# Two-layer transformer trunk with mixed attention and sixteen routed experts

A Trainium2 kernel in Tile, and a series of changes to it. Each change is traced through the code, then its result is given.

Each of two layers runs mixers over 256 rows, a layer norm, a top-two router over sixteen experts, the expert loop and a second layer norm. Weights stream through `raw` tiles of tag `L` (15 slots), and `pump` splits each half, except the plain halves that `part` marks, into a high and a low part on the scalar and vector engines for the matmuls. Tensor-engine instructions run in program order under `manual_schedule`; the other engines are ordered by the dependences that the scheduler derives from tile reads and writes. PSUM is divided into four working banks of tag `g` and four accumulators of tag `acc`. Experts take up to 64 rows each, and a conditional block, `overflow`, adds the rows beyond that.

## The inputs

The reference program's inputs, by name, type and shape:

~~~text
x: float32 [1, 256, 1024]
mem: float32 [1, 256, 1024]
positions: int32 [1, 256]
w_in: float32 [2, 1024, 8192]
lambda_q1: float32 [2, 64]
lambda_k1: float32 [2, 64]
lambda_q2: float32 [2, 64]
lambda_k2: float32 [2, 64]
diff_subln_g: float32 [2, 128]
conv_w: float32 [2, 3, 512]
w_mem_kv: float32 [2, 1024, 1024]
w_br_attn: float32 [2, 1024, 1024]
w_br_conv: float32 [2, 512, 1024]
w_br_mem: float32 [2, 512, 1024]
w_out: float32 [2, 1024, 1024]
ln1_g: float32 [2, 1024]
ln1_b: float32 [2, 1024]
ln2_g: float32 [2, 1024]
ln2_b: float32 [2, 1024]
w_router: float32 [1024, 16]
router_bias: float32 [16]
w_exp_gate: float32 [2, 16, 1024, 512]
w_exp_up: float32 [2, 16, 1024, 512]
w_exp_down: float32 [2, 16, 512, 1024]
~~~

## The kernel

This version passes the check below. Parts that the changes do not touch are left out, as marked.

~~~python
import math
from contextlib import ExitStack, nullcontext
import numpy as np
import concourse.bass as bass
import concourse.tile as tile
from concourse import mybir
from concourse.bass import ds
from concourse._compat import with_exitstack
F32 = mybir.dt.float32
F32R = mybir.dt.float32r
BF = mybir.dt.bfloat16
I32 = mybir.dt.int32
AF = mybir.ActivationFunctionType
OP = mybir.AluOpType
AX = mybir.AxisListType
PE = mybir.EngineType.PE
D = 1024
S = 256
DEPTH = 2
H = 8
KD = D // 128
E = 16
EG = 4
CAP = 64
FF = 512
ALPHA = (2 * DEPTH) ** 0.25
EPS = 1e-5
NEG = -1.0e30
LAM = [0.8 - 0.6 * math.exp(-0.3 * l) for l in range(DEPTH)]
TWO_PI = 2.0 * math.pi
C1 = 6.28125
C2 = float(np.float32(math.floor((TWO_PI - C1) * 2 ** 20) / 2 ** 20))
C3 = float(np.float32(TWO_PI - C1 - C2))
MAGIC = 12582912.0
REV = (0, 0, 0, 1)
WARM = 20
WARM2 = 0
FILL = 20700
MTE = 14
IFE = 15
MAN = None
PU = 3
PG = 3
PH = 1
PA = 1
PC = 1
PD = 1
NU = 5
BETWEEN = 3
AHEAD = 8
MORE = 3
STEADY = 9
HL_BUFS = 6
S_BUFS = 12
X_BUFS = 3
L_BUFS = 15
@with_exitstack
def trunk(ctx: ExitStack, tc: tile.TileContext, x, mem, positions, w_in, lq1, lk1, lq2, lk2, subln, conv_w,
          w_kv, w_ba, w_bc, w_bm, w_out, ln1_g, ln1_b, ln2_g, ln2_b, w_router, r_bias, w_eg, w_eu, w_ed,
          cst, out):
    nc = tc.nc
    const = ctx.enter_context(tc.tile_pool(name="const", bufs=1))
    sb = ctx.enter_context(tc.tile_pool(name="sb", bufs=1))
    ps = ctx.enter_context(tc.tile_pool(name="ps", bufs=1, space=bass.MemoryType.PSUM))
    ctx.enter_context(tc.manual_schedule(engines={PE}))
    def bank(shape, tag="g", dtype=F32):
        return ps.tile(shape, dtype, name="ps_" + tag, tag=tag, bufs=4)
    def big(shape, dtype, name):
        return sb.tile(shape, dtype, name=name, tag="L", bufs=L_BUFS)
    def small(shape, dtype, name):
        return sb.tile(shape, dtype, name=name, tag="S", bufs=S_BUFS)
    def other(shape, dtype, name):
        return sb.tile(shape, dtype, name=name, tag="X", bufs=X_BUFS)
    def row_bcast(src, n):
        return bass.AP(tensor=src.tensor, offset=src.offset, ap=[[0, 128], [1, n]])
    def ws(w, c0):
        return [((slice(0, 8),), w[:, c0:c0 + 256].rearrange("(k p) n -> p k n", p=128))], (8, 256)
    def mv(w, r0, c0):
        return [((slice(0, 4),), w[r0:r0 + 512, c0:c0 + 512].rearrange("(k p) n -> p k n", p=128))], (4, 512)
    def part(w):
        return [mv(w, 0, 0), mv(w, 512, 0) + (True,)]
    def rows(w, r0):
        return [((slice(0, 2),), w[r0:r0 + 256, :].rearrange("(k p) n -> p k n", p=128))], (2, 1024)
    plan = []
    def plan_mem(l):
        plan.extend([ws(w_kv[l], 0), ws(w_kv[l], 256), mv(w_kv[l], 0, 512), mv(w_kv[l], 512, 512)])
    for l in range(DEPTH):
        wi = w_in[l]
        plan_mem(l)
# ... lines 90 to 116 left out
    def fetch():
        i = state["fetched"]
        if i >= len(plan):
            return
        state["fetched"] = i + 1
        parts, (a, b) = plan[i][:2]
        t = sb.tile([128, a, b], F32, name="raw", tag="L", bufs=L_BUFS)
        for (sl,), src in parts:
            nc.sync.dma_start(t[:, sl, :], src)
        raws[i] = t
    def ahead(n=None):
        if n is not None:
            state["ahead"] = n
        while state["fetched"] < min(len(plan), state["taken"] + state["ahead"]):
            fetch()
    def after(ins):
        return tc.issue_after(ins.ins) if ins is not None else nullcontext()
    halves, ready = [], []
    def pump(n=1):
        while n > 0:
            if not halves:
                i = state["taken"]
                if i == len(plan):
                    return
                state["taken"] = i + 1
                raw = raws.pop(i)
                a, b = plan[i][1]
                for h in range(2):
                    if (a, b) == (8, 256):
                        halves.append((raw[:, :, h * 128:(h + 1) * 128], [128, 8, 128], False))
                    else:
                        halves.append((raw[:, h * (a // 2):(h + 1) * (a // 2), :], [128, a // 2, b],
                                       h == 1 and len(plan[i]) > 2))
            src, shape, _ = halves.pop(0)
            hi = sb.tile(shape, F32R, name="hi", tag="hi", bufs=HL_BUFS)
            lo = sb.tile(shape, F32R, name="lo", tag="lo", bufs=HL_BUFS)
            with after(state.get("act")):
                nc.scalar.activation(hi, src, AF.Copy)
            with after(state.get("dve")):
                nc.vector.tensor_tensor(lo, src, hi.bitcast(F32), op=OP.subtract)
            ready.append((hi, lo))
            n -= 1
            if halves and halves[0][2]:
                ready.append(halves.pop()[0])
            if not halves:
                ahead()
    def use():
        if not ready:
            pump()
        return ready.pop(0)
    def take():
        return use(), use()
    def split(hi, lo, src, scale=None):
        if scale is None:
            return (nc.scalar.activation(hi, src, AF.Copy),
                    nc.vector.tensor_tensor(lo, src, hi.bitcast(F32), op=OP.subtract))
        nc.scalar.activation(hi, src, AF.Copy, scale=scale)
        nc.vector.scalar_tensor_tensor(lo, src, scale, hi.bitcast(F32), op0=OP.mult, op1=OP.subtract)
    mm = nc.tensor.matmul
    def ws_block(dst, w, act, k0=0, n=8):
        (wh, wl), (ah, al) = w, act
        for k in range(n):
            mm(dst, wh[:, k0 + k, :], ah[:, k, :], start=(k == 0), stop=False)
            mm(dst, wh[:, k0 + k, :], al[:, k, :], start=False, stop=False)
        for k in range(n):
            mm(dst, wl[:, k0 + k, :], ah[:, k, :], start=False, stop=(k == n - 1))
    ones = const.tile([128, 128], F32, name="ones")
    jp = const.tile([128, 128], I32, name="jp")
    nc.gpsimd.iota(jp, pattern=[[1, 128]], base=0, channel_multiplier=-1)
    mts = {}
    def load_mem(l, eng):
        mt = big([128, 2, D], F32, "mt")
        for t in range(2):
            eng.dma_start(mt[:, t, :], mem[0, t * 128:(t + 1) * 128, :])
        mts[l] = mt
# ... lines 192 to 200 left out
    cc = const.tile([128, 2], F32, name="cc")
# ... lines 202 to 204 left out
    for a, n in ((subln, DEPTH), (conv_w.rearrange("l i (b p) -> (l i b) p", p=128), 12 * DEPTH),
                 (ln1_g.rearrange("l (k p) -> (l k) p", p=128), KD * DEPTH),
                 (ln1_b.rearrange("l (k p) -> (l k) p", p=128), KD * DEPTH),
                 (lq1, 1), (lk1, 1), (lq2, 1), (lk2, 1)):
        src = a if n > 1 else bass.AP(tensor=a.tensor, offset=a.offset, ap=[[128, 1], [1, 128]])
        nc.gpsimd.dma_start(prow[r0:r0 + n, :], src)
        r0 += n
    wr_raw = small([128, KD, E], F32, "wr_raw")
    nc.gpsimd.dma_start(wr_raw, w_router.rearrange("(k p) e -> p k e", p=128))
    rb = const.tile([128, E], F32, name="rb")
    nc.gpsimd.dma_start(rb, row_bcast(r_bias, E))
    i64 = const.tile([128, CAP], F32, name="i64")
    nc.gpsimd.iota(i64, pattern=[[1, CAP]], base=1, channel_multiplier=0, allow_small_or_imprecise_dtypes=True)
    dec16 = const.tile([128, E], F32, name="dec16")
    nc.gpsimd.iota(dec16, pattern=[[-1, E]], base=E, channel_multiplier=0, allow_small_or_imprecise_dtypes=True)
    ident = const.tile([128, 128], F32, name="ident")
    nc.vector.tensor_scalar(ident, jp, 0.0, None, op0=OP.is_equal)
    identb = const.tile([128, 128], BF, name="identb")
    nc.vector.tensor_copy(identb, ident)
    before = const.tile([128, 128], BF, name="before")
    nc.vector.tensor_scalar(before, jp, 0.0, None, op0=OP.is_gt)
    cmask = const.tile([128, 128], F32, name="cmask")
    nc.vector.tensor_scalar(cmask, jp, 0.0, NEG, op0=OP.is_gt, op1=OP.mult)
    onesb = const.tile([128, 128], BF, name="onesb")
    nc.vector.memset(onesb, 1.0)
    nc.gpsimd.memset(ones, 1.0)
    mhalf = const.tile([128, 4], F32, name="mhalf")
    nc.gpsimd.memset(mhalf, -0.5)
    cmask2 = cmask[:, None, :].to_broadcast([128, 2, 128])
    def transposed(src):
        th, tl = big([128, KD, S], F32R, "th"), big([128, KD, S], F32R, "tl")
        for k in range(0, KD, 2):
            b = bank([128, 2, S])
            for a in range(2):
                for t in range(2):
                    nc.tensor.transpose(b[:, a, t * 128:(t + 1) * 128],
                                        src[:, t, (k + a) * 128:(k + a + 1) * 128], ident)
            state["last"] = split(th[:, k:k + 2, :], tl[:, k:k + 2, :], b)
        return th, tl
    def gain_shift(g, b):
        gb = big([128, 2, D], F32, "gb")
        nc.gpsimd.dma_start(gb[:, 0, :], row_bcast(g, D))
        nc.gpsimd.dma_start(gb[:, 1, :], row_bcast(b, D))
        return gb
    def rsqrt(v):
        nc.gpsimd.tensor_scalar(v, v, EPS, None, op0=OP.add)
        nc.gpsimd.tensor_tensor(v, v, mhalf[:, 0:1], op=OP.pow)
    def residual(xt, acc, st, t):
        sm = sb.tile([128, 2], F32, name="rsum", bufs=2)
        nm, rstd = st[:, 0, t:t + 1], st[:, 1, t:t + 1]
        for c in range(2):
            v = xt[:, t, c * 512:(c + 1) * 512]
            nc.vector.scalar_tensor_tensor(v, v, ALPHA, acc[c], op0=OP.mult, op1=OP.add, accum_out=sm[:, c:c + 1])
        nc.vector.tensor_scalar(nm, sm[:, 0:1], sm[:, 1:2], -1.0 / D, op0=OP.add, op1=OP.mult)
        sq = small([128, D], BF, "sqx")
        nc.scalar.activation(sq, xt[:, t, :], AF.Square, bias=nm, accum_out=rstd)
        nc.gpsimd.tensor_scalar(rstd, rstd, 1.0 / D, EPS, op0=OP.mult, op1=OP.add)
        nc.gpsimd.tensor_tensor(rstd, rstd, mhalf[:, 0:1], op=OP.pow)
    def normalise(dst, src, st, gb, t, step=D):
        nc.vector.scalar_tensor_tensor(dst[:, t, :], src[:, t, :], st[:, 0, t:t + 1], gb[:, 0, :],
                                       op0=OP.add, op1=OP.mult)
        for c in range(0, D, step):
            v, b = dst[:, t, c:c + step], gb[:, 1, c:c + step]
            nc.vector.scalar_tensor_tensor(v, v, st[:, 1, t:t + 1], b, op0=OP.mult, op1=OP.add)
    kv = {}
    def mem_units(l):
        act = mT.pop(l)
        km = [small([128, 2, S], F32, "km") for _ in range(2)]
        vm = [small([128, 512], F32, "vm") for _ in range(2)]
        kv[l] = km, vm
        for j in range(2):
            b = bank([128, 2, S])
            w = take()
            for i in range(2):
                ws_block(b[:, i, :], w[i], act)
                yield 2600
            nc.scalar.activation(km[j], b, AF.Copy)
        yield from mv_units(act, vm)
    def mv_units(act, dsts):
        ah, al = act
        b = [bank([128, 512]) for _ in range(2)]
        for i in range(2):
            w = take()
            for h in range(2):
                wh, wl = w[h]
                for a, ww in ((ah, wh), (al, wh), (ah, wl)):
                    for kk in range(2):
                        k = 4 * i + 2 * h + kk
                        for t in range(2):
                            mm(b[t], a[:, k, t * 128:(t + 1) * 128], ww[:, kk, :],
                               start=(k == 0 and a is ah and ww is wh),
                               stop=(k == KD - 1 and ww is wl))
                yield 2600
        for t in range(2):
            nc.scalar.activation(dsts[t], b[t], AF.Copy)
    mT = {0: transposed(mts.pop(0))}
    state["act"], state["dve"] = state["last"]
    units = mem_units(0)
    for _ in range(NU):
        next(units)
    state["act"] = state["dve"] = None
    xT = transposed(xt)
    for _ in units:
        pass
# ... lines 309 to 313 left out
    for name, quarter in (("sin", 0.0), ("cos", 0.25)):
        n = small([128, S], F32, "n")
        nc.vector.tensor_scalar(n, ang, 1.0 / TWO_PI, quarter, op0=OP.mult, op1=OP.add)
        nc.vector.tensor_scalar(n, n, MAGIC, None, op0=OP.add)
        nc.vector.tensor_scalar(n, n, MAGIC, None, op0=OP.subtract)
        r = small([128, S], F32, "r")
        nc.vector.scalar_tensor_tensor(r, n, -C1, ang, op0=OP.mult, op1=OP.add)
        nc.vector.scalar_tensor_tensor(r, n, -C2, r, op0=OP.mult, op1=OP.add)
        nc.vector.scalar_tensor_tensor(r, n, -C3, r, op0=OP.mult, op1=OP.add)
        if quarter:
            nc.vector.tensor_scalar(r, r, math.pi / 2, None, op0=OP.add)
# ... lines 325 to 329 left out
        tab = const.tile([128, S], F32, name=name)
# ... lines 331 to 338 left out
    def columns():
        b = bank([128, 62])
        nc.tensor.transpose(b, prow, ident[0:62, 0:62])
        pcol = const.tile([128, 62], F32, name="pcol")
        nc.vector.tensor_copy(pcol, b)
        lpr = const.tile([128, 2], F32, name="lpr")
# ... lines 345 to 348 left out
        for l in range(DEPTH):
            wg, wb = const.tile([128, KD, E], F32, name=f"wr{l}"), small([128, KD, E], F32, "wb")
# ... lines 351 to 355 left out
        par["subs"] = const.tile([128, DEPTH], F32, name="subs")
# ... lines 357 to 359 left out
    def sums(lpr, wbs):
        lexp = const.tile([128, 2, DEPTH], F32, name="lexp")
# ... lines 362 to 365 left out
        nlam = par["nlam"] = const.tile([128, DEPTH], F32, name="nlam")
# ... lines 367 to 371 left out
        wsum = par["wsum"] = const.tile([128, DEPTH, E], F32, name="wsum")
        nc.scalar.activation(wsum, b[:, 0], AF.Copy)
        bw = par["bw"] = const.tile([128, DEPTH, E], F32, name="bw")
        nc.vector.tensor_tensor(bw, b[:, 1], rb[:, None, :].to_broadcast([128, DEPTH, E]), op=OP.add)
    def proj(l, xT, qk, vt, br, late2):
        def one():
            b = bank([128, 2, S])
            w = take()
            for i in range(2):
                ws_block(b[:, i, :], w[i], xT)
                yield 2600
            return b
# ... lines 384 to 423 left out
    def softmax_parts(b, width, scale, n=2):
        st = sb.tile([128, 3, 2], F32, name="smm", bufs=4)
        nc.vector.tensor_reduce(st[:, 0, :n], b, axis=AX.X, op=OP.max)
        nc.vector.tensor_scalar(st[:, 0, :n], st[:, 0, :n], -scale, None, op0=OP.mult)
        p = small([128, n, width], F32, "p")
        for c in range(n):
            nc.scalar.activation(p[:, c, :], b[:, c, :], AF.Exp, scale=scale, bias=st[:, 0, c:c + 1],
                                 accum_out=st[:, 1, c:c + 1])
        nc.vector.reciprocal(st[:, 2, :n], st[:, 1, :n])
        return p, st[:, 2, :]
    def attention(l, p, qk, vt, yT, fill, values):
# ... lines 435 to 437 left out
        for h in range(2):
            st = sb.tile([128, 3, 2, 2], F32, name="sm", bufs=4)
# ... lines 440 to 487 left out
        ss = sb.tile([128, 2, 2], F32, name="ss", bufs=2)
# ... lines 489 to 536 left out
    def mixers(l, xT, done):
# ... lines 538 to 540 left out
        def late():
            yT.extend([big([128, KD, S], F32R, "yh"), big([128, KD, S], F32R, "yl")])
        def late2():
            if "c" in br:
                return
            ch, cl = big([128, KD, S], F32R, "ch"), big([128, KD, S], F32R, "cl")
            br["c"] = ch[:, 0:4, :], cl[:, 0:4, :]
            br["m"] = ch[:, 4:8, :], cl[:, 4:8, :]
        gen = proj(l, xT, qk, vt, br, late2)
        def fill(ns):
            while ns > 0:
                try:
                    ns -= next(gen)
                except StopIteration:
                    return
        def values(i):
            while (i, "v") not in qk:
                next(gen)
# ... lines 559 to 631 left out
        return acc
    def turn(xt, t, copies):
        rT = []
        for k in range(0, KD, 4):
# ... lines 636 to 639 left out
            if copies[k // 4]:
                nc.vector.tensor_copy(r, b)
            else:
                nc.scalar.activation(r, b, AF.Copy)
            rT.append(r)
        return rT
    def scores(l, rT, lt, t):
        b = bank([E, 128])
        for k in range(KD):
            mm(b, wr[l][:, k, :], rT[k // 4][:, k % 4, :], start=(k == 0), stop=(k == KD - 1))
        return nc.scalar.activation(lt[:, t * 128:(t + 1) * 128], b, AF.Copy)
    def route(l, lt, st):
        def rt(shape, name, dtype=F32):
            return sb.tile(shape, dtype, name=name)
        nm, rstd = st[:, 0, :], st[:, 1, :]
        b2 = bank([128, 2, E])
        for t in range(2):
            nc.tensor.transpose(b2[:, t, :], lt[:, t * 128:(t + 1) * 128], ident[0:E, 0:E])
        warm(WARM)
        sh = [128, 2, E]
        v = nc.vector
        lg, l2, key, asb, gw = rt(sh, "lg"), rt(sh, "l2"), rt(sh, "key"), rt(sh, "asb", BF), rt(sh, "gw")
        og = rt([128, 2, 4], "og")
        mx = rt([128, 6, 2], "mx")
        col = lambda i, t: mx[:, i, t:t + 1]
        T = range(2)
        for t in T:
            v.scalar_tensor_tensor(lg[:, t], par["wsum"][:, l, :], nm[:, t:t + 1], b2[:, t, :], op0=OP.mult, op1=OP.add)
        for t in T:
            v.scalar_tensor_tensor(lg[:, t], lg[:, t], rstd[:, t:t + 1], par["bw"][:, l, :], op0=OP.mult, op1=OP.add)
        oh = [rt(sh, f"oh{i}") for i in range(2)]
        def first_of_max(src, i, dst):
            v.tensor_reduce(mx[:, i, :], src, axis=AX.X, op=OP.max)
            for t in T:
                v.scalar_tensor_tensor(key[:, t], src[:, t], col(i, t), dec16, op0=OP.is_equal, op1=OP.mult)
            v.tensor_reduce(mx[:, 2 + i, :], key, axis=AX.X, op=OP.max)
            for t in T:
                v.tensor_scalar(dst[:, t], key[:, t], col(2 + i, t), None, op0=OP.is_equal)
        first_of_max(lg, 0, oh[0])
        v.tensor_reduce(og.rearrange("p t g -> p (t g)"), oh[0].rearrange("p t (g e) -> p (t g) e", g=4),
                        axis=AX.X, op=OP.max)
        v.scalar_tensor_tensor(l2, oh[0], NEG, lg, op0=OP.mult, op1=OP.add)
        v.tensor_scalar(og, og, 1.0, -NEG, op0=OP.subtract, op1=OP.mult)
        v.tensor_tensor(l2.rearrange("p t (g e) -> p (t g) e", g=4), l2.rearrange("p t (g e) -> p (t g) e", g=4),
                        og.rearrange("p t g -> p (t g)")[:, :, None].to_broadcast([128, 8, 4]), op=OP.add)
        first_of_max(l2, 1, oh[1])
        v.tensor_add(asb, oh[0], oh[1])
        b = bank([128, 3, E])
        mm(b[:, 0, :], before, asb[:, 0, :], start=True, stop=True)
        mm(b[:, 1, :], onesb, asb[:, 0, :], start=True, stop=False)
        mm(b[:, 1, :], before, asb[:, 1, :], start=False, stop=True)
        mm(b[:, 2, :], onesb, asb[:, 0, :], start=True, stop=False)
        mm(b[:, 2, :], onesb, asb[:, 1, :], start=False, stop=True)
        slot = rt(sh, "slot")
        v.scalar_tensor_tensor(slot, b[:, 0:2, :], 1.0, asb, op0=OP.add, op1=OP.mult)
        warm(WARM2)
        yield slot
        cnti = rt([128, 1], "cnti", I32)
        v.tensor_reduce(cnti, b[:, 2, :], axis=AX.X, op=OP.max)
        g = nc.gpsimd
        w2, w1 = mx[:, 4, :], mx[:, 5, :]
        g.tensor_tensor(w2, mx[:, 1, :], mx[:, 0, :], op=OP.subtract)
        nc.scalar.activation(w2, w2, AF.Exp)
        g.tensor_scalar(w1, w2, 1.0, None, op0=OP.add)
        v.reciprocal(w1, w1)
        g.tensor_tensor(w2, w2, w1, op=OP.mult)
        gx, rem = rt(sh, "gx"), rt(sh, "rem")
        g.tensor_tensor(gw, oh[0], w1[:, :, None].to_broadcast(sh), op=OP.mult)
        g.tensor_tensor(rem, oh[1], w2[:, :, None].to_broadcast(sh), op=OP.mult)
        g.tensor_tensor(gw, gw, rem, op=OP.add)
        gp = rt([128, 2, E, 3], "gp", BF)
        g.tensor_copy(gp[:, :, :, 0], gw)
        g.tensor_tensor(rem, gw, gp[:, :, :, 0], op=OP.subtract)
        g.tensor_copy(gp[:, :, :, 1], rem)
        g.tensor_tensor(rem, rem, gp[:, :, :, 1], op=OP.subtract)
        g.tensor_copy(gp[:, :, :, 2], rem)
        g.tensor_scalar(gx, slot, CAP + 0.5, 1.0 / ALPHA, op0=OP.is_ge, op1=OP.mult)
        g.tensor_tensor(gx, gx, gw, op=OP.mult)
        yield gx, gp, cnti
    def overflow(l, xt, gx):
        xf = big([128, KD, S], F32, "xf")
        for k in range(0, KD, 2):
            b = bank([128, 2, S])
            for a in range(2):
                for t in range(2):
                    nc.tensor.transpose(b[:, a, t * 128:(t + 1) * 128],
                                        xt[:, t, (k + a) * 128:(k + a + 1) * 128], ident)
            nc.vector.tensor_copy(xf[:, k:k + 2, :], b)
        with tc.For_i(0, E, 1) as e:
            pr = []
            for w in (w_eg[l], w_eu[l]):
                b = [bank([128, FF]) for _ in range(2)]
                for k in range(KD):
                    wt = other([128, FF], F32, "wt")
                    nc.sync.dma_start(wt, w[ds(e, 1), k * 128:(k + 1) * 128, :].rearrange("o p n -> p (o n)"))
                    for t in range(2):
                        mm(b[t], xf[:, k, t * 128:(t + 1) * 128], wt, start=(k == 0), stop=(k == KD - 1))
                pr.append(b)
            hs = []
            for t in range(2):
                hx = other([128, FF], F32, "hx")
                nc.scalar.activation(hx, pr[0][t], AF.Silu)
                nc.vector.tensor_mul(hx, pr[1][t], hx)
                hs.append(hx)
            hT = big([128, 4, S], F32, "hTx")
            for t in range(2):
                b = bank([128, 4, 128])
                for f in range(4):
                    nc.tensor.transpose(b[:, f, :], hs[t][:, f * 128:(f + 1) * 128], ident)
                nc.vector.tensor_copy(hT[:, :, t * 128:(t + 1) * 128], b)
            for c in range(2):
                b = [bank([128, 512]) for _ in range(2)]
                for f in range(4):
                    wt = other([128, 512], F32, "wt")
                    nc.sync.dma_start(wt, w_ed[l][ds(e, 1), f * 128:(f + 1) * 128, c * 512:(c + 1) * 512]
                                      .rearrange("o p n -> p (o n)"))
                    for t in range(2):
                        mm(b[t], hT[:, f, t * 128:(t + 1) * 128], wt, start=(f == 0), stop=(f == 3))
                for t in range(2):
                    v = xt[:, t, c * 512:(c + 1) * 512]
                    nc.vector.scalar_tensor_tensor(v, b[t], gx[:, t, ds(e, 1)], v, op0=OP.mult, op1=OP.add)
    def warm(n):
        if n:
            b = bank([128, 4, 128])
            for _ in range(n):
                for i in range(4):
                    mm(b[:, i, :], identb, onesb, start=True, stop=True)
    def moe(l, xt, lt, st, gb):
        routing = route(l, lt, st)
        slot = next(routing)
        xh, xl = big([128, 2, D], F32R, "xh"), big([128, 2, D], F32R, "xl")
        for t in range(2):
            normalise(xt, xt, st, gb, t)
            nc.scalar.activation(xh[:, t, :], xt[:, t, :], AF.Copy)
            nc.vector.tensor_tensor(xl[:, t, :], xt[:, t, :], xh[:, t, :].bitcast(F32), op=OP.subtract)
        PF, XG, CT, GS = {}, {}, {}, {}
        def places(g):
            pf = small([128, 2, EG, CAP], F32R, "pf")
            ins = nc.vector.tensor_tensor(pf, i64[:, None, None, :].to_broadcast([128, 2, EG, CAP]),
                                          slot[:, :, g * EG:(g + 1) * EG, None].to_broadcast([128, 2, EG, CAP]),
                                          op=OP.is_equal)
            if g == 0:
                state["dve"] = ins
            PF[g] = pf
        def gather(g):
            h = [big([128, 4, EG, 2 * CAP], F32R, f"xg{i}") for i in range(2)]
            h.append(small([128, 2, EG, CAP], F32, "xgf"))
            XG[g] = h
            pf = PF[g]
            for k in range(KD):
                yield
                b = bank([128, 2, EG, CAP])
                for i, xs in enumerate((xh, xl)):
                    full = k >= KD - 2
                    for t in range(2):
                        mm(b[:, 0 if full else i], xs[:, t, k * 128:(k + 1) * 128], pf[:, t],
                           start=(t == 0 and not (full and i)), stop=(t == 1 and not (full and not i)))
                if full:
                    src, dst = b[:, 0], h[2][:, k - KD + 2]
                else:
                    src, dst = b, h[k // 4][:, k % 4].rearrange("p e (h s) -> p h e s", h=2)
                nc.scalar.activation(dst, src, AF.Copy)
        def scatter_maps(g):
            pd = small([128, 2 * EG, 2, CAP], BF, "pd")
            nc.scalar.activation(pd, PF[g].bitcast(F32).rearrange("p t e s -> p (t e) s")[:, :, None, :]
                                 .to_broadcast([128, 2 * EG, 2, CAP]), AF.Copy)
            yield
            b = bank([128, EG, 4])
            for e in range(EG):
                for t in range(2):
                    mm(b[:, e, 0:3], pd[:, t * EG + e], gp[:, t, g * EG + e, :], start=(t == 0), stop=(t == 1))
            gs = sb.tile([128, EG], F32, name="gs", bufs=2)
            nc.vector.tensor_reduce(gs, b[:, :, 0:3], axis=AX.X, op=OP.add)
            GS[g] = gs
            CT[g] = [small([128, 2, S], F32R, "ct") for _ in range(2)]
            for e in range(0, EG, 2):
                yield
                b = bank([128, 2, S])
                for i in range(2):
                    for t in range(2):
                        mm(b[:, i, t * 128:(t + 1) * 128], pd[:, t * EG + e + i], identb, start=True, stop=True)
                nc.scalar.activation(CT[g][e // 2], b, AF.Copy)
        def group(g):
            places(g)
            yield from gather(g)
            yield from scatter_maps(g)
            yield
# ... lines 827 to 831 left out
        for _ in range(KD):
            next(prep)
        acc = [[bank([128, 512], "acc") for _ in range(2)] for _ in range(2)]
        def up(e, mids=None):
            b = bank([128, FF])
            xg = XG[e // EG]
            def one(n, w):
                for ww in w:
                    for kk in range(2):
                        mm(b, xg[n // 2][:, 2 * (n % 2) + kk, e % EG, :], ww[:, kk, :],
                           start=(n == 0 and kk == 0 and ww is w[0]), stop=(n == 2 and kk == 1 and ww is w[1]))
            one(0, use())
            one(1, use())
            w, plain = use(), use()
            for kk in range(2):
                mm(b[0:CAP], xg[2][:, kk, e % EG, :], plain[:, kk, :], start=False, stop=False)
            if mids:
                mids()
            one(2, w)
            return b
        def copied(b):
            r = small([CAP, FF], F32, "up")
            nc.scalar.activation(r, b[CAP:128], AF.Copy)
            return r
        def total(b, r):
            nc.vector.tensor_tensor(r, b[0:CAP], r, op=OP.add)
            return r
        def gated(e, u, g):
            nc.vector.scalar_tensor_tensor(g, u, GS[e // EG][0:CAP, e % EG:e % EG + 1], g,
                                           op0=OP.mult, op1=OP.mult)
            return g
        def hidden(gate):
            b = bank([128, 4, CAP])
            for f in range(4):
                nc.tensor.transpose(b[:, f, :], gate[:, f * 128:(f + 1) * 128], ident[0:CAP, 0:CAP])
            h = small([128, 4, 2 * CAP], F32R, "hT")
            split(h[:, :, 0:CAP], h[:, :, CAP:], b)
            return h
        def down(h, between):
            ys = []
            for c in range(2):
                b = bank([128, 512])
                for i in range(2):
                    w = use()
                    for ww in w:
                        for kk in range(2):
                            f = 2 * i + kk
                            mm(b, h[:, f, :], ww[:, kk, :], start=(f == 0 and ww is w[0]),
                               stop=(f == 3 and ww is w[1]))
                yh, yl = small([128, 512], F32R, "yh"), small([128, 512], F32R, "yl")
                split(yh, yl, b)
                ys.append((yh, yl))
                if c == 0:
                    between()
            return ys
        def combine(e, ys, cs=(0, 1)):
            ct = CT[e // EG][e % EG // 2]
            for t in range(2):
                for c in cs:
                    for i in range(2):
                        mm(acc[t][c], ct[:, e % 2, t * 128:(t + 1) * 128], ys[c][i],
                           start=(e == 0 and i == 0), stop=(e == E - 1 and i == 1))
        g = up(0)
        g = total(g, copied(g))
        state["act"] = state["dve"] = None
        for _ in prep:
            pass
        nc.scalar.activation(g, g, AF.Silu)
        pump(3)
        ctx2 = tc.manual_schedule(engines=MAN) if MAN else nullcontext()
        with ctx2:
            pend, u = None, None
            for e in range(E):
                if e + 1 < E:
                    u = up(e)
                    pump(PU)
                    u = total(u, copied(u))
                h = gated(e, u, g)
                if e % EG == 0 and e // EG + 1 < E // EG:
                    prep = group(e // EG + 1)
                if e % EG < 3:
                    for _ in range(4):
                        next(prep, None)
                if e == E - 5:
                    xt = big([128, 2, D], F32, "xt")
                    for t in range(2):
                        nc.vector.tensor_tensor(xt[:, t, :], xl[:, t, :].bitcast(F32), xh[:, t, :].bitcast(F32),
                                                op=OP.add)
                if e == E - 4 and l + 1 < DEPTH:
                    load_mem(l + 1, nc.gpsimd)
                if e == MTE and l + 1 < DEPTH:
                    mT[l + 1] = transposed(mts.pop(l + 1))
                hT = []
                if e + 1 < E:
                    def middle():
                        pump(PG)
                        hT.append(hidden(h))
                        pump(PH)
                    gb_ = up(e + 1, middle)
                    r = copied(gb_)
                    pump(PA)
                    g = total(gb_, r)
                    nc.scalar.activation(g, g, AF.Silu)
                else:
                    hT.append(hidden(h))
                if pend is not None:
                    combine(*pend)
                if e + 2 == E:
                    u = up(e + 1)
                    u = total(u, copied(u))
                pump(PC)
                pend = e, down(hT[0], lambda: pump(PD))
                if e == IFE:
                    most = nc.values_load(cnti[0:1, 0:1], min_val=0, max_val=S)
                    with tc.If(most > CAP):
                        overflow(l, xt, gx)
            for c in range(2):
                combine(*pend, (c,))
        return xt, acc
    for l in range(DEPTH):
        gb, rT, st = [], [], sb.tile([128, 2, 2], F32, name="lnst", bufs=2)
        lt = small([E, S], F32, "lt")
        def done(t, acc):
            if t == 0:
                gb.append(gain_shift(ln1_g[l], ln1_b[l]))
            if t == 2:
                rT.append(turn(xt, 0, REV[0:2]))
                return
            residual(xt, acc[t], st, t)
            if t == 1:
                scores(l, rT[0], lt, 0)
                rT.append(turn(xt, 1, REV[2:4]))
                state["act"] = scores(l, rT[1], lt, 1)
        mixers(l, xT, done)
        xt, acc = moe(l, xt, lt, st, gb[0])
        last = l + 1 == DEPTH
        gb, st = gain_shift(ln2_g[l], ln2_b[l]), sb.tile([128, 2, 2], F32, name="lnst", bufs=2)
        for t in range(2):
            residual(xt, acc[t], st, t)
        src, xt = xt, big([128, 2, D], F32, "xt")
        for t in range(2):
            normalise(xt, src, st, gb, t, 512 if last else D)
            if last:
                for c in range(2):
                    sl = slice(c * 512, (c + 1) * 512)
                    (nc.sync, nc.scalar)[c].dma_start(out[0, t * 128:(t + 1) * 128, sl], xt[:, t, sl])
        if not last:
            units = mem_units(l + 1)
            ns = 0
            while ns < FILL:
                ns += next(units)
            xT = transposed(xt)
            for _ in units:
                pass
_INS = ['x', 'mem', 'positions', 'w_in', 'lambda_q1', 'lambda_k1', 'lambda_q2', 'lambda_k2', 'diff_subln_g',
        'conv_w', 'w_mem_kv', 'w_br_attn', 'w_br_conv', 'w_br_mem', 'w_out', 'ln1_g', 'ln1_b', 'ln2_g', 'ln2_b',
        'w_router', 'router_bias', 'w_exp_gate', 'w_exp_up', 'w_exp_down']
def _consts():
    inv = (10000.0 ** (-np.arange(0, 64, 2, dtype=np.float64) / 64)).astype(np.float32)
    sign = np.where((np.arange(128) // 32) % 2 == 0, -1.0, 1.0).astype(np.float32)
    return np.stack([np.tile(inv, 4), sign], axis=1)
def kernel(**inputs):
    import concourse.bacc as bacc
    from concourse.bass_utils import run_bass_kernel_spmd
    nc = bacc.Bacc("TRN2", target_bir_lowering=False, num_devices=1)
    arrays, args = {}, []
    for name in _INS:
        a = np.ascontiguousarray(inputs[name])
        arrays["in_" + name] = a
        args.append(nc.dram_tensor("in_" + name, a.shape, mybir.dt.from_np(a.dtype), kind="ExternalInput").ap())
    arrays["consts"] = _consts()
    args.append(nc.dram_tensor("consts", arrays["consts"].shape, F32, kind="ExternalInput").ap())
    args.append(nc.dram_tensor("out_0", (1, S, D), F32, kind="ExternalOutput").ap())
    with tile.TileContext(nc) as tc:
        trunk(tc, *args)
    r = run_bass_kernel_spmd(nc, [arrays], core_ids=[0])
    return r.results[0]["out_0"]
~~~

## The check

Each version is built for the chip and then run in the instruction-level simulator with its race detector on. The run must end, and the outputs must be finite and agree with the reference within bounds. A version can fail by a data race (a PSUM bank conflict among them), a semaphore race, a deadlock, NaN or inf, wrong values, a read of memory that it has not written, or a refusal by the build. The simulator fills memory that was never written with NaN and refuses most reads of bytes that still belong to an earlier tile. Tile gives a tile its slot at its first write; tiles of one tag take their slots in the order in which the code first writes them, while other ready work may be reordered; a deadlock over slots is found when the kernel is built.

## Change 1, to the kernel above

~~~diff
--- before.py
+++ after.py
@@ -260,12 +260,29 @@
         nc.scalar.activation(sq, xt[:, t, :], AF.Square, bias=nm, accum_out=rstd)
         nc.gpsimd.tensor_scalar(rstd, rstd, 1.0 / D, EPS, op0=OP.mult, op1=OP.add)
         nc.gpsimd.tensor_tensor(rstd, rstd, mhalf[:, 0:1], op=OP.pow)
-    def normalise(dst, src, st, gb, t, step=D):
-        nc.vector.scalar_tensor_tensor(dst[:, t, :], src[:, t, :], st[:, 0, t:t + 1], gb[:, 0, :],
-                                       op0=OP.add, op1=OP.mult)
-        for c in range(0, D, step):
-            v, b = dst[:, t, c:c + step], gb[:, 1, c:c + step]
-            nc.vector.scalar_tensor_tensor(v, v, st[:, 1, t:t + 1], b, op0=OP.mult, op1=OP.add)
+    def normalise(xt, st, gb, t):
+        v = xt[:, t, :]
+        nc.vector.scalar_tensor_tensor(v, v, st[:, 0, t:t + 1], gb[:, 0, :], op0=OP.add, op1=OP.mult)
+        nc.vector.scalar_tensor_tensor(v, v, st[:, 1, t:t + 1], gb[:, 1, :], op0=OP.mult, op1=OP.add)
+    def layer_norm(xt, accs, gb, step=D, dst=None):
+        st = sb.tile([128, 2, 2, 6], F32, name="st")
+        mvt = sb.tile([128, 2, 2], F32, name="mvt")
+        for c in range(2):
+            for t in range(2):
+                v = xt[:, t, c * 512:(c + 1) * 512]
+                nc.vector.scalar_tensor_tensor(v, v, ALPHA, accs[t][c], op0=OP.mult, op1=OP.add)
+                nc.vector.bn_stats(st[:, t, c, :], v)
+                if c:
+                    nc.vector.bn_aggr(mvt[:, t, :], st[:, t])
+                    rsqrt(mvt[:, t, 1:2])
+        for t in range(2):
+            for s0 in range(0, D, step):
+                s1 = s0 + step
+                v = xt[:, t, s0:s1]
+                nc.vector.scalar_tensor_tensor(v, v, mvt[:, t, 0:1], gb[:, 0, s0:s1], op0=OP.subtract, op1=OP.mult)
+                nc.vector.scalar_tensor_tensor(v, v, mvt[:, t, 1:2], gb[:, 1, s0:s1], op0=OP.mult, op1=OP.add)
+                if dst is not None:
+                    (nc.sync, nc.scalar)[s0 > 0].dma_start(dst[t * 128:(t + 1) * 128, s0:s1], v)
     kv = {}
     def mem_units(l):
         act = mT.pop(l)
@@ -769,7 +786,7 @@
         slot = next(routing)
         xh, xl = big([128, 2, D], F32R, "xh"), big([128, 2, D], F32R, "xl")
         for t in range(2):
-            normalise(xt, xt, st, gb, t)
+            normalise(xt, st, gb, t)
             nc.scalar.activation(xh[:, t, :], xt[:, t, :], AF.Copy)
             nc.vector.tensor_tensor(xl[:, t, :], xt[:, t, :], xh[:, t, :].bitcast(F32), op=OP.subtract)
         PF, XG, CT, GS = {}, {}, {}, {}
@@ -965,16 +982,7 @@
         mixers(l, xT, done)
         xt, acc = moe(l, xt, lt, st, gb[0])
         last = l + 1 == DEPTH
-        gb, st = gain_shift(ln2_g[l], ln2_b[l]), sb.tile([128, 2, 2], F32, name="lnst", bufs=2)
-        for t in range(2):
-            residual(xt, acc[t], st, t)
-        src, xt = xt, big([128, 2, D], F32, "xt")
-        for t in range(2):
-            normalise(xt, src, st, gb, t, 512 if last else D)
-            if last:
-                for c in range(2):
-                    sl = slice(c * 512, (c + 1) * 512)
-                    (nc.sync, nc.scalar)[c].dma_start(out[0, t * 128:(t + 1) * 128, sl], xt[:, t, sl])
+        layer_norm(xt, acc, gain_shift(ln2_g[l], ln2_b[l]), *((512, out[0]) if last else ()))
         if not last:
             units = mem_units(l + 1)
             ns = 0
~~~

The second layer norm moves from `residual` and a copying `normalise` into `layer_norm`, which works in place on `xt`, takes statistics from `bn_stats` and `bn_aggr`, and issues the last layer's stores. Two things are to be checked: whether `mvt` holds each row's mean and reciprocal deviation, `EPS` included, before it scales `xt`, and whether tag `L` gets its slots without a circular wait when no second `xt` is allocated.

For each row block `t`, the passes `c == 0` and `c == 1` each update 512 columns of `xt` and write one six-value record `st[:, t, c, :]`. `bn_aggr` stands under `if c:`, so it reads both records, 1,024 columns, and fills `mvt[:, t, :]`. Column 0, the mean, is subtracted from `v`. Column 1, the variance, passes through `rsqrt`, which adds `EPS` and raises the sum to -0.5 from `mhalf`. The vector engine's scaling reads that column later, behind a wait on gpsimd's write, so it multiplies by the reciprocal deviation.

During `layer_norm` in layer 0, tag `L` holds `xt`, `gb`, the `mT[1]` pair and, at `STEADY = 9`, nine untaken `raw` tiles: 13 of 15. No copy of `xt` claims another slot. `gb` is free after the last scaling.

`FILL` needs eight calls of 2600, so every matmul on the `mT[1]` pair is queued before `transposed(xt)`. Even with that pair still held, `th` and `tl` make 9 + 2 + 1 + 2 = 14. Every release that `th` and `tl` need depends on earlier instructions only, so no circle forms.

Verdict: it passes the check.

Result: the version passed the check.

## Change 2, on top of change 1

~~~diff
--- before.py
+++ after.py
@@ -264,25 +264,20 @@
         v = xt[:, t, :]
         nc.vector.scalar_tensor_tensor(v, v, st[:, 0, t:t + 1], gb[:, 0, :], op0=OP.add, op1=OP.mult)
         nc.vector.scalar_tensor_tensor(v, v, st[:, 1, t:t + 1], gb[:, 1, :], op0=OP.mult, op1=OP.add)
-    def layer_norm(xt, accs, gb, step=D, dst=None):
+    def layer_norm(xt, accs, gb):
         st = sb.tile([128, 2, 2, 6], F32, name="st")
         mvt = sb.tile([128, 2, 2], F32, name="mvt")
-        for c in range(2):
-            for t in range(2):
+        for t in range(2):
+            for c in range(2):
                 v = xt[:, t, c * 512:(c + 1) * 512]
                 nc.vector.scalar_tensor_tensor(v, v, ALPHA, accs[t][c], op0=OP.mult, op1=OP.add)
                 nc.vector.bn_stats(st[:, t, c, :], v)
-                if c:
-                    nc.vector.bn_aggr(mvt[:, t, :], st[:, t])
-                    rsqrt(mvt[:, t, 1:2])
+            nc.vector.bn_aggr(mvt[:, t, :], st[:, t])
+            rsqrt(mvt[:, t, 1:2])
         for t in range(2):
-            for s0 in range(0, D, step):
-                s1 = s0 + step
-                v = xt[:, t, s0:s1]
-                nc.vector.scalar_tensor_tensor(v, v, mvt[:, t, 0:1], gb[:, 0, s0:s1], op0=OP.subtract, op1=OP.mult)
-                nc.vector.scalar_tensor_tensor(v, v, mvt[:, t, 1:2], gb[:, 1, s0:s1], op0=OP.mult, op1=OP.add)
-                if dst is not None:
-                    (nc.sync, nc.scalar)[s0 > 0].dma_start(dst[t * 128:(t + 1) * 128, s0:s1], v)
+            v = xt[:, t, :]
+            nc.vector.scalar_tensor_tensor(v, v, mvt[:, t, 0:1], gb[:, 0, :], op0=OP.subtract, op1=OP.mult)
+            nc.vector.scalar_tensor_tensor(v, v, mvt[:, t, 1:2], gb[:, 1, :], op0=OP.mult, op1=OP.add)
     kv = {}
     def mem_units(l):
         act = mT.pop(l)
@@ -709,7 +704,6 @@
         mm(b[:, 2, :], onesb, asb[:, 1, :], start=False, stop=True)
         slot = rt(sh, "slot")
         v.scalar_tensor_tensor(slot, b[:, 0:2, :], 1.0, asb, op0=OP.add, op1=OP.mult)
-        warm(WARM2)
         yield slot
         cnti = rt([128, 1], "cnti", I32)
         v.tensor_reduce(cnti, b[:, 2, :], axis=AX.X, op=OP.max)
@@ -901,10 +895,10 @@
                 if c == 0:
                     between()
             return ys
-        def combine(e, ys, cs=(0, 1)):
+        def combine(e, ys):
             ct = CT[e // EG][e % EG // 2]
             for t in range(2):
-                for c in cs:
+                for c in range(2):
                     for i in range(2):
                         mm(acc[t][c], ct[:, e % 2, t * 128:(t + 1) * 128], ys[c][i],
                            start=(e == 0 and i == 0), stop=(e == E - 1 and i == 1))
@@ -936,7 +930,7 @@
                                                 op=OP.add)
                 if e == E - 4 and l + 1 < DEPTH:
                     load_mem(l + 1, nc.gpsimd)
-                if e == MTE and l + 1 < DEPTH:
+                if e == E - 2 and l + 1 < DEPTH:
                     mT[l + 1] = transposed(mts.pop(l + 1))
                 hT = []
                 if e + 1 < E:
@@ -962,8 +956,7 @@
                     most = nc.values_load(cnti[0:1, 0:1], min_val=0, max_val=S)
                     with tc.If(most > CAP):
                         overflow(l, xt, gx)
-            for c in range(2):
-                combine(*pend, (c,))
+            combine(*pend)
         return xt, acc
     for l in range(DEPTH):
         gb, rT, st = [], [], sb.tile([128, 2, 2], F32, name="lnst", bufs=2)
@@ -981,16 +974,18 @@
                 state["act"] = scores(l, rT[1], lt, 1)
         mixers(l, xT, done)
         xt, acc = moe(l, xt, lt, st, gb[0])
-        last = l + 1 == DEPTH
-        layer_norm(xt, acc, gain_shift(ln2_g[l], ln2_b[l]), *((512, out[0]) if last else ()))
-        if not last:
+        layer_norm(xt, acc, gain_shift(ln2_g[l], ln2_b[l]))
+        if l + 1 < DEPTH:
             units = mem_units(l + 1)
             ns = 0
-            while ns < FILL:
+            while ns < 10000:
                 ns += next(units)
             xT = transposed(xt)
             for _ in units:
                 pass
+        else:
+            for t in range(2):
+                nc.sync.dma_start(out[0, t * 128:(t + 1) * 128, :], xt[:, t, :])
 _INS = ['x', 'mem', 'positions', 'w_in', 'lambda_q1', 'lambda_k1', 'lambda_q2', 'lambda_k2', 'diff_subln_g',
         'conv_w', 'w_mem_kv', 'w_br_attn', 'w_br_conv', 'w_br_mem', 'w_out', 'ln1_g', 'ln1_b', 'ln2_g', 'ln2_b',
         'w_router', 'router_bias', 'w_exp_gate', 'w_exp_up', 'w_exp_down']
~~~

`layer_norm` walks `t` before `c`, the final `combine` calls merge, the fill before `transposed(xt)` shrinks to 10000, and the last layer stores whole rows after normalising. Two things are to be checked: whether the `km` bank that `mem_units` leaves uncopied at the shorter fill lets `transposed` get its banks, and whether both stores to `out` cover every row after the last write of `xt`.

Each `next(units)` returns 2600, so the loop stops after four calls, at 10400. `mem_units` has then copied the bank of `km[0]` and run both `ws_block` calls for `km[1]`, whose copy stands after the yield. One of four `g` banks is held; three remain for the four that `transposed` requests in turn. Each is read only by the two instructions of `split`, which write `th` and `tl`. Their `L` slots exist: nine untaken `raw` tiles at `STEADY = 9`, the `mT[1]` pair, `xt`, `th` and `tl` make 14 of 15. So `split` runs and a freed bank serves the fourth request. The `km[1]` matmuls are queued ahead of the transposes, so nothing waits on later work.

The last write of `xt[:, t, :]` is the scaling by `mvt[:, t, 1:2]`, over all 1,024 columns. The `else` branch runs at `l` = 1 and stores rows 0–127 and 128–255 in full. Each store reads `xt` and waits for that write, so `out` is covered with final values.

Verdict: it passes the check.

Result: the version passed the check.

## Change 3, to the kernel above

This one passes the check and is taken as given; a later change starts from it.

~~~diff
--- before.py
+++ after.py
@@ -34,11 +34,8 @@
 MAGIC = 12582912.0
 REV = (0, 0, 0, 1)
 WARM = 20
-WARM2 = 0
 FILL = 20700
 MTE = 14
-IFE = 15
-MAN = None
 PU = 3
 PG = 3
 PH = 1
@@ -692,7 +689,6 @@
         mm(b[:, 2, :], onesb, asb[:, 1, :], start=False, stop=True)
         slot = rt(sh, "slot")
         v.scalar_tensor_tensor(slot, b[:, 0:2, :], 1.0, asb, op0=OP.add, op1=OP.mult)
-        warm(WARM2)
         yield slot
         cnti = rt([128, 1], "cnti", I32)
         v.tensor_reduce(cnti, b[:, 2, :], axis=AX.X, op=OP.max)
@@ -898,55 +894,53 @@
             pass
         nc.scalar.activation(g, g, AF.Silu)
         pump(3)
-        ctx2 = tc.manual_schedule(engines=MAN) if MAN else nullcontext()
-        with ctx2:
-            pend, u = None, None
-            for e in range(E):
-                if e + 1 < E:
-                    u = up(e)
-                    pump(PU)
-                    u = total(u, copied(u))
-                h = gated(e, u, g)
-                if e % EG == 0 and e // EG + 1 < E // EG:
-                    prep = group(e // EG + 1)
-                if e % EG < 3:
-                    for _ in range(4):
-                        next(prep, None)
-                if e == E - 5:
-                    xt = big([128, 2, D], F32, "xt")
-                    for t in range(2):
-                        nc.vector.tensor_tensor(xt[:, t, :], xl[:, t, :].bitcast(F32), xh[:, t, :].bitcast(F32),
-                                                op=OP.add)
-                if e == E - 4 and l + 1 < DEPTH:
-                    load_mem(l + 1, nc.gpsimd)
-                if e == MTE and l + 1 < DEPTH:
-                    mT[l + 1] = transposed(mts.pop(l + 1))
-                hT = []
-                if e + 1 < E:
-                    def middle():
-                        pump(PG)
-                        hT.append(hidden(h))
-                        pump(PH)
-                    gb_ = up(e + 1, middle)
-                    r = copied(gb_)
-                    pump(PA)
-                    g = total(gb_, r)
-                    nc.scalar.activation(g, g, AF.Silu)
-                else:
+        pend, u = None, None
+        for e in range(E):
+            if e + 1 < E:
+                u = up(e)
+                pump(PU)
+                u = total(u, copied(u))
+            h = gated(e, u, g)
+            if e % EG == 0 and e // EG + 1 < E // EG:
+                prep = group(e // EG + 1)
+            if e % EG < 3:
+                for _ in range(4):
+                    next(prep, None)
+            if e == E - 5:
+                xt = big([128, 2, D], F32, "xt")
+                for t in range(2):
+                    nc.vector.tensor_tensor(xt[:, t, :], xl[:, t, :].bitcast(F32), xh[:, t, :].bitcast(F32),
+                                            op=OP.add)
+            if e == E - 4 and l + 1 < DEPTH:
+                load_mem(l + 1, nc.gpsimd)
+            if e == MTE and l + 1 < DEPTH:
+                mT[l + 1] = transposed(mts.pop(l + 1))
+            hT = []
+            if e + 1 < E:
+                def middle():
+                    pump(PG)
                     hT.append(hidden(h))
-                if pend is not None:
-                    combine(*pend)
-                if e + 2 == E:
-                    u = up(e + 1)
-                    u = total(u, copied(u))
-                pump(PC)
-                pend = e, down(hT[0], lambda: pump(PD))
-                if e == IFE:
-                    most = nc.values_load(cnti[0:1, 0:1], min_val=0, max_val=S)
-                    with tc.If(most > CAP):
-                        overflow(l, xt, gx)
-            for c in range(2):
-                combine(*pend, (c,))
+                    pump(PH)
+                gb_ = up(e + 1, middle)
+                r = copied(gb_)
+                pump(PA)
+                g = total(gb_, r)
+                nc.scalar.activation(g, g, AF.Silu)
+            else:
+                hT.append(hidden(h))
+            if pend is not None:
+                combine(*pend)
+            if e + 2 == E:
+                u = up(e + 1)
+                u = total(u, copied(u))
+            pump(PC)
+            pend = e, down(hT[0], lambda: pump(PD))
+            if e + 1 == E:
+                most = nc.values_load(cnti[0:1, 0:1], min_val=0, max_val=S)
+                with tc.If(most > CAP):
+                    overflow(l, xt, gx)
+        for c in range(2):
+            combine(*pend, (c,))
         return xt, acc
     for l in range(DEPTH):
         gb, rT, st = [], [], sb.tile([128, 2, 2], F32, name="lnst", bufs=2)
@@ -983,6 +977,9 @@
             xT = transposed(xt)
             for _ in units:
                 pass
+        else:
+            for t in range(2):
+                nc.sync.dma_start(out[0, t * 128:(t + 1) * 128, :], xt[:, t, :])
 _INS = ['x', 'mem', 'positions', 'w_in', 'lambda_q1', 'lambda_k1', 'lambda_q2', 'lambda_k2', 'diff_subln_g',
         'conv_w', 'w_mem_kv', 'w_br_attn', 'w_br_conv', 'w_br_mem', 'w_out', 'ln1_g', 'ln1_b', 'ln2_g', 'ln2_b',
         'w_router', 'router_bias', 'w_exp_gate', 'w_exp_up', 'w_exp_down']
~~~

## Change 4, on top of change 3

This one passes the check and is taken as given; a later change starts from it.

~~~diff
--- before.py
+++ after.py
@@ -34,8 +34,11 @@
 MAGIC = 12582912.0
 REV = (0, 0, 0, 1)
 WARM = 20
+WARM2 = 0
 FILL = 20700
 MTE = 14
+IFE = 15
+MAN = None
 PU = 3
 PG = 3
 PH = 1
@@ -689,6 +692,7 @@
         mm(b[:, 2, :], onesb, asb[:, 1, :], start=False, stop=True)
         slot = rt(sh, "slot")
         v.scalar_tensor_tensor(slot, b[:, 0:2, :], 1.0, asb, op0=OP.add, op1=OP.mult)
+        warm(WARM2)
         yield slot
         cnti = rt([128, 1], "cnti", I32)
         v.tensor_reduce(cnti, b[:, 2, :], axis=AX.X, op=OP.max)
@@ -977,9 +981,6 @@
             xT = transposed(xt)
             for _ in units:
                 pass
-        else:
-            for t in range(2):
-                nc.sync.dma_start(out[0, t * 128:(t + 1) * 128, :], xt[:, t, :])
 _INS = ['x', 'mem', 'positions', 'w_in', 'lambda_q1', 'lambda_k1', 'lambda_q2', 'lambda_k2', 'diff_subln_g',
         'conv_w', 'w_mem_kv', 'w_br_attn', 'w_br_conv', 'w_br_mem', 'w_out', 'ln1_g', 'ln1_b', 'ln2_g', 'ln2_b',
         'w_router', 'router_bias', 'w_exp_gate', 'w_exp_up', 'w_exp_down']
~~~

## Change 5, on top of change 4

~~~diff
--- before.py
+++ after.py
@@ -260,12 +260,29 @@
         nc.scalar.activation(sq, xt[:, t, :], AF.Square, bias=nm, accum_out=rstd)
         nc.gpsimd.tensor_scalar(rstd, rstd, 1.0 / D, EPS, op0=OP.mult, op1=OP.add)
         nc.gpsimd.tensor_tensor(rstd, rstd, mhalf[:, 0:1], op=OP.pow)
-    def normalise(dst, src, st, gb, t, step=D):
-        nc.vector.scalar_tensor_tensor(dst[:, t, :], src[:, t, :], st[:, 0, t:t + 1], gb[:, 0, :],
-                                       op0=OP.add, op1=OP.mult)
-        for c in range(0, D, step):
-            v, b = dst[:, t, c:c + step], gb[:, 1, c:c + step]
-            nc.vector.scalar_tensor_tensor(v, v, st[:, 1, t:t + 1], b, op0=OP.mult, op1=OP.add)
+    def normalise(xt, st, gb, t):
+        v = xt[:, t, :]
+        nc.vector.scalar_tensor_tensor(v, v, st[:, 0, t:t + 1], gb[:, 0, :], op0=OP.add, op1=OP.mult)
+        nc.vector.scalar_tensor_tensor(v, v, st[:, 1, t:t + 1], gb[:, 1, :], op0=OP.mult, op1=OP.add)
+    def layer_norm(xt, accs, gb, step=D, dst=None):
+        st = sb.tile([128, 2, 2, 6], F32, name="st")
+        mvt = sb.tile([128, 2, 2], F32, name="mvt")
+        for c in range(2):
+            for t in range(2):
+                v = xt[:, t, c * 512:(c + 1) * 512]
+                nc.vector.scalar_tensor_tensor(v, v, ALPHA, accs[t][c], op0=OP.mult, op1=OP.add)
+                nc.vector.bn_stats(st[:, t, c, :], v)
+                if c:
+                    nc.vector.bn_aggr(mvt[:, t, :], st[:, t])
+                    rsqrt(mvt[:, t, 1:2])
+        for t in range(2):
+            for s0 in range(0, D, step):
+                s1 = s0 + step
+                v = xt[:, t, s0:s1]
+                nc.vector.scalar_tensor_tensor(v, v, mvt[:, t, 0:1], gb[:, 0, s0:s1], op0=OP.subtract, op1=OP.mult)
+                nc.vector.scalar_tensor_tensor(v, v, mvt[:, t, 1:2], gb[:, 1, s0:s1], op0=OP.mult, op1=OP.add)
+                if dst is not None:
+                    (nc.sync, nc.scalar)[s0 > 0].dma_start(dst[t * 128:(t + 1) * 128, s0:s1], v)
     kv = {}
     def mem_units(l):
         act = mT.pop(l)
@@ -769,7 +786,7 @@
         slot = next(routing)
         xh, xl = big([128, 2, D], F32R, "xh"), big([128, 2, D], F32R, "xl")
         for t in range(2):
-            normalise(xt, xt, st, gb, t)
+            normalise(xt, st, gb, t)
             nc.scalar.activation(xh[:, t, :], xt[:, t, :], AF.Copy)
             nc.vector.tensor_tensor(xl[:, t, :], xt[:, t, :], xh[:, t, :].bitcast(F32), op=OP.subtract)
         PF, XG, CT, GS = {}, {}, {}, {}
@@ -963,16 +980,7 @@
         mixers(l, xT, done)
         xt, acc = moe(l, xt, lt, st, gb[0])
         last = l + 1 == DEPTH
-        gb, st = gain_shift(ln2_g[l], ln2_b[l]), sb.tile([128, 2, 2], F32, name="lnst", bufs=2)
-        for t in range(2):
-            residual(xt, acc[t], st, t)
-        src, xt = xt, big([128, 2, D], F32, "xt")
-        for t in range(2):
-            normalise(xt, src, st, gb, t, 512 if last else D)
-            if last:
-                for c in range(2):
-                    sl = slice(c * 512, (c + 1) * 512)
-                    (nc.sync, nc.scalar)[c].dma_start(out[0, t * 128:(t + 1) * 128, sl], xt[:, t, sl])
+        layer_norm(xt, acc, gain_shift(ln2_g[l], ln2_b[l]), *((512, out[0]) if last else ()))
         if not last:
             units = mem_units(l + 1)
             ns = 0
~~~

The closing norm of each layer becomes `layer_norm`, which updates `xt` in place from `bn_stats` and `bn_aggr` results and stores half rows for the last layer. Two things are to be checked: whether the halves sent from `layer_norm` cover all of `out` once their final values are in `xt`, and whether `rsqrt` on `mvt[:, t, 1:2]` gives the same scale that `residual` gave through `rstd`.

When `last` holds, `step` is 512 and `dst` is `out[0]`. For each `t` and each `s0` of 0 and 512, two vector instructions rewrite `v`, and the `dma_start` that follows reads the same `v`. The second vector instruction is the last write of those columns, and the store waits for it. `mvt` is already complete for both blocks, because the first loop ends with `bn_aggr` and `rsqrt` for each. Four stores of 128 × 512 cover the 256 × 1,024 elements once, and later passes touch other columns or rows.

`residual` summed `Square` of the row plus `nm` over 1,024 columns, multiplied by `1.0 / D`, added `EPS` and raised the result to -0.5. `layer_norm` lets `bn_aggr` combine two records of 512 columns into a mean and a variance, and `rsqrt` adds the same `EPS` and applies the same -0.5 from `mhalf[:, 0:1]`. Both give one over the root of variance plus `EPS`.

The sign agrees too: `nm` was the negated mean and was added, while `mvt[:, t, 0:1]` is subtracted.

Verdict: it passes the check.

Result: the version passed the check.

## Change 6, on top of change 2

~~~diff
--- before.py
+++ after.py
@@ -32,13 +32,10 @@
 C2 = float(np.float32(math.floor((TWO_PI - C1) * 2 ** 20) / 2 ** 20))
 C3 = float(np.float32(TWO_PI - C1 - C2))
 MAGIC = 12582912.0
-REV = (0, 0, 0, 1)
-WARM = 20
-WARM2 = 0
-FILL = 20700
-MTE = 14
-IFE = 15
-MAN = None
+REV = (0, 0, 0, 0)
+WARM = 0
+IFE = 13
+MAN = {PE, mybir.EngineType.DVE, mybir.EngineType.Activation}
 PU = 3
 PG = 3
 PH = 1
~~~

Constants change: `REV` and `WARM` become zero, `IFE` becomes 13, `MAN` puts the vector and scalar engines under manual order in the expert loop, and unused constants go. Two things are to be checked: whether `xf` and `hTx` get `L` slots inside the `If` from tiles released before it, and whether in program order no write to a slot waits on an instruction queued behind it.

`overflow` writes `xf`, and inside its loop `hTx` while `xf` is still read by each pass: the block needs two `L` slots. It is scheduled as one unit, so both must be free before it starts. In layer 0 at `e == 13`, tag `L` holds `mt`, loaded at `e == E - 4`, `xt`, rebuilt at `e == E - 5`, and the two gathered tiles of group 3. Ten pumps per expert leave `ready` with the three splits and the plain half for `up(14)`, whose `raw` stays held; at `STEADY = 9`, nine untaken ones follow. That makes 4 + 10 = 14 of 15, one free.

Their last readers come later. `mt` is read by the transposes at `e == E - 2`, group 3 by `up(14)` and `up(15)`, the plain half by `up(14)`, and the nine by `pump` on the scalar and vector engines, two of them last by `up(15)`, which reads their plain halves. `xt` is read by the block itself and by `layer_norm`.

`MAN` now keeps those engines, like the tensor engine, in program order. The `If` waits for a second slot; every slot waits for an instruction behind the `If`; those instructions wait for the `If`. The circle closes at build time.

Verdict: it deadlocks.

Result: the version deadlocked.

~~~text
DeadlockException: Deadlock detected!
Tile xf_5862 (needed by I-5861, BassTileConditionalBlock from kernel.py::954) is waiting for a slot of tag 'L' of pool 'sb' (bufs=15); only 14 of that tag's slots are held (by mt_5615, raw_5637, raw_5655, raw_5681, raw_5700, raw_5738, raw_5744, raw_5769, raw_5787, raw_5813, raw_5832, xg0_5006, xg1_5007, xt_5480), but this control-flow block can't start until as many are free as its body uses.
If the tiles on a line above must be live at the same time, raise bufs= for their tag or give some of them another tag.
  line 1005, in kernel: with tile.TileContext(nc) as tc:
~~~
